# A change to a kernel

A Trainium2 kernel in Tile for eight cores. Each change is traced through the code before it is run; then its result is given, and at the end why.

## The inputs

From the reference program:

~~~python
D_MODEL = 1024
BATCH = 1
SEQ = 2048
DEPTH = 1
CTX_LEN = 256
GRID_W = 64
EXPAND = 2
MIX_WIDTH = EXPAND * D_MODEL
HGRN_WIDTH = MIX_WIDTH // 2
FOURIER_WIDTH = MIX_WIDTH - HGRN_WIDTH
HGRN_HEAD_DIM = 128
HGRN_HEADS = HGRN_WIDTH // HGRN_HEAD_DIM
FOURIER_GROUPS = 4
FOURIER_GROUP_DIM = FOURIER_WIDTH // FOURIER_GROUPS
IN_WIDTH = 5 * HGRN_WIDTH + 2 * FOURIER_WIDTH
CHUNK = 32
POS_BASE = 10000.0
EPS = 1e-6
F_MIN = 1e-6
kernel_name = "hybrid_hgrn2_fnet_prefix"
F32 = jnp.float32
_drawn_inputs = setup_float32
def setup_float32(seed: int = 0) -> dict:
    key = jax.random.key(0)
    ks = jax.random.split(key, 14)
    d = D_MODEL
    nrm = lambda k, s: jax.random.normal(k, s, dtype=F32)
    return {
        "x": nrm(ks[0], (BATCH, SEQ, d)),
        "c": nrm(ks[1], (BATCH, d)),
        "ctx": nrm(ks[2], (BATCH, CTX_LEN, d)),
        "c_ctx": nrm(ks[3], (d,)),
        "norm_w": 1.0 + 0.02 * nrm(ks[4], (DEPTH, d)),
        "w_ada": 0.5 * d ** -0.5 * nrm(ks[5], (DEPTH, d, 3 * d)),
        "b_ada": 0.01 * nrm(ks[6], (DEPTH, 3 * d)),
        "w_in": d ** -0.5 * nrm(ks[7], (DEPTH, d, IN_WIDTH)),
        "lower_bounds": 1.0 + 0.1 * nrm(ks[8], (2, DEPTH, HGRN_WIDTH)),
        "hgrn_norm_w": 1.0 + 0.02 * nrm(ks[9], (DEPTH, HGRN_WIDTH)),
        "w_fourier": FOURIER_GROUP_DIM ** -0.5 * nrm(ks[10], (DEPTH, FOURIER_GROUPS, FOURIER_GROUP_DIM, FOURIER_GROUP_DIM)),
        "b_fourier": 0.01 * nrm(ks[11], (DEPTH, FOURIER_WIDTH)),
        "w_out": MIX_WIDTH ** -0.5 * nrm(ks[12], (DEPTH, MIX_WIDTH, d)),
        "final_norm_w": 1.0 + 0.02 * nrm(ks[13], (d,)),
    }
def setup_float32(seed=0):
    import zlib
    import numpy as np
    out = dict(_drawn_inputs(seed))
    spreads = {}
    factors = {'ctx': 51.148,
     'c_ctx': 64.0,
     'norm_w': 8.0,
     'b_ada': 8.0,
     'hgrn_norm_w': 27.864,
     'b_fourier': 51.017,
     'final_norm_w': 7.815}
    for name, (base, spread) in spreads.items():
        noise = np.random.default_rng([zlib.crc32(name.encode()), seed]).standard_normal(out[name].shape)
        drawn = base * np.exp(spread * noise) if base else spread * noise
        out[name] = __import__('jax').numpy.asarray(drawn.astype(out[name].dtype))
    for name, factor in factors.items():
        out[name] = (out[name] * factor).astype(out[name].dtype)
    return out
def setup_inputs():
    return {k: jnp.asarray(v).astype(jnp.bfloat16) for k, v in setup_float32(0).items()}
~~~

## The kernel

This version passes the check below. Lines that stand in the diff are not repeated here, as marked.

~~~python
import numpy as np
# ... lines 2 to 7 stand in the diff
BF = mybir.dt.bfloat16
U8 = mybir.dt.uint8
AF = mybir.ActivationFunctionType
OP = mybir.AluOpType
ALL = ("core_a", "core_b", "hbm")
G8 = [list(range(8))]
L = 2048
D = 1024
EPS = 1e-6
F_MIN = 1e-6
LEVELS = (1, 2, 4, 8, 16)
def input_shard_spec():
    return {
        "x": (None, ALL, None),
        "ctx": (None, ALL, None),
        "w_ada": (None, None, ALL),
        "b_ada": (None, ALL),
        "hgrn_norm_w": (None, ALL),
        "b_fourier": (None, ALL),
        "w_fourier": (None, ("core_a", "core_b"), None, "hbm"),
    }
def _bf(a):
    return np.ascontiguousarray(a).astype(ml_dtypes.bfloat16)
def _pos_table():
    quarter = D // 4
    omega = np.power(10000.0, -np.arange(quarter) / quarter)
    t = np.arange(L)
    row, col = (t // 64)[:, None] * omega, (t % 64)[:, None] * omega
    return np.concatenate([np.sin(row), np.cos(row), np.sin(col), np.cos(col)], -1)
def _tables():
    out = {"pos": _bf(_pos_table())}
    a = np.arange(256)
    ang = 2 * np.pi * ((a[:, None] * a[None]) % 256) / 256
    cc = np.concatenate([np.cos(ang), np.sin(ang)], 1) / 16.0
    out["chan"] = _bf(cc.reshape(2, 128, 512).transpose(1, 0, 2))
    t = np.arange(1, 1025)
    k = np.arange(0, 1025)
    ang = 2 * np.pi * ((t[:, None] * k[None]) % L) / L
    half = np.where(t == 1024, 0.5, 1.0)[:, None]
    s = 1.0 / np.sqrt(L)
    c = np.cos(ang) * half * s
    sn = np.sin(ang) * half * s
    out["cosx"] = _bf(c[:, 1024].reshape(8, 128).T)
    out["cost"] = _bf(c[:, :1024].reshape(8, 128, 1024).transpose(1, 0, 2))
    out["sint"] = _bf(sn[:, :1024].reshape(8, 128, 1024).transpose(1, 0, 2))
    out["ident"] = _bf(np.eye(128))
    i = np.arange(128)
    ms = [(i[:, None] == i[None])]
    for h in LEVELS:
        bi, bj = i[:, None] // h, i[None] // h
        ms.append((bi // 2 == bj // 2) & (bi != bj))
    m = np.stack(ms, 0).astype(np.uint8)
    out["mask"] = np.ascontiguousarray(m.transpose(1, 0, 2))
    return out
def kernel(tc, ins, outs):
    nc = tc.nc
    out = outs[0]
    tab = {k: nc.inline_tensor(v, name="tb_" + k) for k, v in _tables().items()}
    pid = nc.sync.partition_id()
    import contextlib
    with contextlib.ExitStack() as es:
        P = es.enter_context(tc.sbuf_pool(name="p", bufs=1))
        W = es.enter_context(tc.sbuf_pool(name="w", bufs=2))
        PS = es.enter_context(tc.psum_pool(name="ps", bufs=1))
        placed = []
        def sb(shape, dt, name, a=0, b=9):
            size = int(np.prod(shape[1:])) * (4 if dt == F32 else 1 if dt == U8 else 2)
            size = -(-size // 32) * 32
            busy = sorted((o, o + z) for o, z, a_, b_ in placed if not (b_ < a or b < a_))
            off = 0
            for lo, hi in busy:
                if off + size <= lo:
                    break
                off = max(off, hi)
            placed.append((off, size, a, b))
            return P.tile(shape, dt, name=name, offset=off)
        def mm(shape=(128, 512), dt=F32, tag="mm", bufs=4):
            return PS.tile(list(shape), dt, name=tag, tag=tag, bufs=bufs)
        def vap(t, off, dims, p0=0, np_=128):
            a = t[:]
            pst = a.ap[0][0]
            return bass.AP(a.tensor, a.offset + p0 * pst + off, [[pst, np_]] + [list(d) for d in dims])
        ident = sb([128, 128], BF, "ident")
        nc.sync.dma_start(ident[:], tab["ident"][:])
        xs = sb([128, 2, D], BF, "xs", 0, 0)
        nc.sync.dma_start(xs[:], ins["x"][0].rearrange("(j p) d -> p j d", p=128))
        pos = sb([128, 2, D], BF, "pos", 0, 0)
        nc.sync.dma_start(pos[:], tab["pos"][bass.ds(pid * 256, 256), :].rearrange("(j p) d -> p j d", p=128))
        cx = sb([32, D], BF, "cx", 0, 0)
        nc.sync.dma_start(cx[:], ins["ctx"][0])
        rows = sb([29, 128], BF, "rows", 0, 0)
        nc.sync.dma_start(rows[0:8, :], ins["c"][:].flatten().rearrange("(k p) -> k p", p=128))
        nc.sync.dma_start(rows[8:16, :], ins["c_ctx"][:].rearrange("(k p) -> k p", p=128))
        nc.sync.dma_start(rows[16:24, :], ins["norm_w"][:].flatten().rearrange("(k p) -> k p", p=128))
        nc.sync.dma_start(rows[24:27, :], ins["b_ada"][:].flatten().rearrange("(k p) -> k p", p=128))
        nc.sync.dma_start(rows[27:28, :], ins["hgrn_norm_w"][:])
        nc.sync.dma_start(rows[28:29, :], ins["b_fourier"][:])
        wada = sb([128, 8, 384], BF, "wada", 0, 0)
        nc.sync.dma_start(wada[:], ins["w_ada"][0].rearrange("(k p) n -> p k n", p=128))
        wi = ins["w_in"][0].rearrange("(k p) n -> p k n", p=128)
        wu = sb([128, 8, 256], BF, "wu", 0, 1)
        uoff = (pid // 2) * 256 + 5 * 1024
        nc.sync.dma_start(wu[:], wi[:, :, bass.ds(uoff, 256)])
        wfo = sb([128, 2, 128], BF, "wfo", 0, 1)
        nc.sync.dma_start(wfo[:], ins["w_fourier"][0, 0].rearrange("(k p) n -> p k n", p=128))
        chan = sb([128, 2, 512], BF, "chan", 0, 1)
        nc.sync.dma_start(chan[:], tab["chan"][:])
        wcol = {}
        for nm, j in (("zf", 1), ("zb", 2), ("v", 0), ("q", 3), ("ga", 4), ("gf", 6)):
            wcol[nm] = sb([128, 8, 128], BF, "w_" + nm, 0, 2)
            nc.sync.dma_start(wcol[nm][:], wi[:, :, bass.ds(pid * 128 + j * 1024, 128)])
        mask = sb([128, 6, 128], U8, "mask", 0, 3)
        nc.sync.dma_start(mask[:], tab["mask"][:])
        mhalf = sb([128, 2], F32, "mhalf")
        nc.gpsimd.memset(mhalf[:], -0.5)
        def rstd_of(ss, n, np_, nm):
            t = sb([128, n], F32, nm + "_m")
            nc.vector.tensor_scalar(t[:np_], ss[:np_], 1.0 / D, EPS, OP.mult, OP.add)
            r = sb([128, n], F32, nm + "_r")
# ... lines 127 to 133 stand in the diff
            nc.scalar.activation(junk[:], xp[:, j], AF.Square, accum_out=ssx[:, j:j + 1])
        rx = rstd_of(ssx, 2, 128, "rx")
        ssc = sb([128, 1], F32, "ssc")
        nc.scalar.activation(junk[:32], cx[:], AF.Square, accum_out=ssc[:32])
        rc = rstd_of(ssc, 1, 32, "rc")
        hn = sb([128, 2, D], BF, "hn", 0, 0)
        for j in range(2):
            nc.vector.tensor_scalar(hn[:, j], xp[:, j], rx[:, j:j + 1], None, OP.mult)
        hc = sb([32, D], BF, "hc", 0, 0)
        nc.vector.tensor_scalar(hc[:], cx[:], rc[:32], None, OP.mult)
        hT = sb([128, 8, 256], BF, "hT", 0, 1)
        hcT = sb([128, 8, 32], BF, "hcT", 0, 1)
        for kk in range(4):
            t = mm((128, 2, 256), BF, "tr", 2)
            for a in range(2):
                for j in range(2):
                    nc.tensor.transpose(t[:, a, j * 128:(j + 1) * 128],
                                        hn[:, j, (2 * kk + a) * 128:(2 * kk + a + 1) * 128], ident[:])
            (nc.vector.tensor_copy if kk % 2 else nc.scalar.copy)(hT[:, 2 * kk:2 * kk + 2], t[:])
        t = mm((128, 8, 32), BF, "tr", 2)
        for k in range(8):
            nc.tensor.transpose(t[:, k], hc[:, k * 128:(k + 1) * 128], ident[:32, :32])
        nc.vector.tensor_copy(hcT[:], t[:])
        t = mm((128, 32), BF, "tr", 2)
        nc.tensor.transpose(t[:, 0:29].opt() if False else vap(t, 0, [[1, 29]]), rows[:], ident[:29, :29])
        cols = sb([128, 32], F32, "cols")
        nc.vector.tensor_copy(cols[:, 0:29], t[:, 0:29])
        sig = sb([128, 16], F32, "sig", 0, 0)
        nc.scalar.activation(sig[:], cols[:, 0:16], AF.Sigmoid)
        scb = sb([128, 2, 8], BF, "scb", 0, 0)
        nc.vector.tensor_tensor(scb[:].rearrange("p a b -> p (a b)"), sig[:], cols[:, 0:16], OP.mult)
        adaT = sb([128, 6], F32, "adaT")
        pa = mm()
        for j in range(3):
            for k in range(8):
                nc.tensor.matmul(pa[:, 2 * j:2 * j + 2], lhsT=wada[:, k, j * 128:(j + 1) * 128],
                                 rhs=scb[:, :, k], start=(k == 0), stop=(k == 7))
        for j in range(3):
            nc.vector.tensor_scalar(adaT[:, 2 * j:2 * j + 2], pa[:, 2 * j:2 * j + 2],
                                    cols[:, 24 + j:25 + j], None, OP.add)
        ada = sb([128, 24, 2], F32, "ada")
        hall = sb([128, 8, 2048], BF, "hall", 0, 1)
        hcall = sb([128, 8, 256], BF, "hcall", 0, 1)
        tile_mesh_allgather_device(tc, ada[:].rearrange("p (r j) c -> p r (j c)", r=8), adaT[:],
                                   "R p f -> S p R f", replica_groups=G8)
        tile_mesh_allgather_device(tc, hcall[:], hcT[:].rearrange("p k t -> p (k t)"),
                                   "R p f -> S p R f", replica_groups=G8)
        tile_mesh_allgather_device(tc, hall[:], hT[:].rearrange("p k t -> p (k t)"),
                                   "R p f -> S p R f", replica_groups=G8)
        smul = sb([128, 8, 2], F32, "smul")
        for c in range(2):
            nc.vector.scalar_tensor_tensor(smul[:, :, c], ada[:, 8:16, c], 1.0, cols[:, 16:24], OP.add, OP.mult)
        wuT = sb([128, 2, 1024], BF, "wuT", 1, 1)
        for c in range(2):
            for kk in range(2):
                t = mm((128, 512), BF, "tr", 2)
                for a in range(4):
                    nc.tensor.transpose(t[:, a * 128:(a + 1) * 128],
                                        wu[:, kk * 4 + a, c * 128:(c + 1) * 128], ident[:])
                (nc.vector.tensor_copy if kk % 2 else nc.scalar.copy)(
                    wuT[:, c, kk * 512:(kk + 1) * 512], t[:])
        mcs = sb([128, 2, 256], BF, "mcs", 1, 1)
        for m in range(2):
            t = mm()
            for cs in range(2):
                for k in range(2):
                    nc.tensor.matmul(t[:, cs * 128:(cs + 1) * 128],
                                     lhsT=chan[:, k, cs * 256 + m * 128: cs * 256 + (m + 1) * 128],
                                     rhs=wfo[:, k], start=(k == 0), stop=(k == 1))
            nc.vector.tensor_copy(mcs[:, m], t[:, 0:256])
        wab = sb([128, 8, 256], BF, "wab", 1, 3)
        wabn = sb([128, 8, 256], BF, "wabn", 1, 3)
        for kk in range(4):
            t = mm()
            for a in range(2):
                for m in range(2):
                    nc.tensor.matmul(t[:, a * 256:(a + 1) * 256],
                                     lhsT=wuT[:, m, (2 * kk + a) * 128:(2 * kk + a + 1) * 128],
                                     rhs=mcs[:, m], start=(m == 0), stop=(m == 1))
            nc.scalar.copy(wab[:, 2 * kk:2 * kk + 2].rearrange("p a b -> p (a b)"), t[:])
# ... lines 214 to 318 stand in the diff
                nc.tensor.matmul(t[:, 0:256], lhsT=hm[:, k, f0:f0 + 128], rhs=wab[:, k], start=(k == 0), stop=False)
# ... lines 320 to 377 stand in the diff
                    lv4 = lv[:].rearrange("p (c t) -> p c t", c=4)
# ... lines 379 to 403 stand in the diff
                    nc.scalar.copy(Sh[d_][:, c], S0[d_][:])
# ... lines 405 to 411 stand in the diff
        nc.gpsimd.memset(ones[:], 1.0 / 128)
        epsc = sb([128, 1], F32, "epsc")
# ... lines 414 to 428 stand in the diff
            nc.tensor.matmul(ms[:], lhsT=ones[:], rhs=o2[:], start=True, stop=True)
            lnv = W.tile([128, 512], F32, name="lnv")
            nc.scalar.activation(lnv[:], ms[:], AF.Ln, bias=epsc[:])
# ... lines 432 to 465 stand in the diff
        gbc = sb([128, D], F32, "gbc", 5, 6)
        for n in range(2):
            t = mm()
            for a in range(4):
                k = n * 4 + a
                dg = W.tile([128, 128], BF, name="dg")
# ... lines 472 to 498 stand in the diff
~~~

## The check

Each version is built for the chip and then run in the instruction-level simulator with its race detector on. The run must end, and the outputs must be finite and agree with the reference within bounds. A version can fail by a data race, a semaphore race, a deadlock, NaN or inf, wrong values, a read of memory that it has not written, or a refusal by the build. The simulator fills memory that was never written with NaN and refuses most reads of bytes that still belong to an earlier tile. Tile gives a tile its slot at its first write; tiles of one tag take their slots in the order in which the code first writes them, while other ready work may be reordered; a deadlock over slots is found when the kernel is built.

## Change 1, to the kernel above

~~~diff
--- before.py
+++ after.py
@@ -2,6 +2,8 @@
 import ml_dtypes
 import concourse.bass as bass
 from concourse import mybir
+from concourse.libnrt import PhysicalAddress
+from concourse import replica_groups as rgs
 from concourse.kernels.custom_comms.mesh import (
     tile_mesh_allgather_device, tile_mesh_alltoall_device)
 F32 = mybir.dt.float32
@@ -127,7 +129,7 @@
             nc.gpsimd.tensor_tensor(r[:np_], t[:np_], mhalf[:np_, 0:n], OP.pow)
             return r
         junk = sb([128, D], BF, "junk", 0, 9)
-        xp = sb([128, 2, D], F32, "xp", 0, 9)
+        xp = sb([128, 2, D], BF, "xp", 0, 9)
         nc.vector.tensor_tensor(xp[:], xs[:], pos[:], OP.add)
         ssx = sb([128, 2], F32, "ssx")
         for j in range(2):
@@ -214,105 +216,121 @@
         nc.vector.tensor_copy(wabn[:, :, 0:128], wab[:, :, 0:128])
         nc.vector.tensor_scalar(wabn[:, :, 128:256], wab[:, :, 128:256], -1.0, None, OP.mult)
         hm = sb([128, 8, L], BF, "hm", 1, 3)
-        hcm = sb([128, 8, 256], BF, "hcm", 1, 1)
         hall4 = hall[:].rearrange("p r (k t) -> p r k t", k=8)
         hcall4 = hcall[:].rearrange("p r (k t) -> p r k t", k=8)
         for k in range(8):
+            nc.vector.tensor_scalar(hm[:, k].rearrange("p (r t) -> p r t", r=8), hall4[:, :, k],
+                                    smul[:, k, 0:1], ada[:, k, 0:1], OP.mult, OP.add)
+        hcm = sb([128, 8, 256], BF, "hcm", 1, 3)
+        for k in range(8):
             nc.vector.tensor_scalar(hcm[:, k].rearrange("p (r t) -> p r t", r=8), hcall4[:, :, k],
                                     smul[:, k, 1:2], ada[:, k, 1:2], OP.mult, OP.add)
-        for k in range(8):
-            nc.vector.tensor_scalar(hm[:, k].rearrange("p (r t) -> p r t", r=8), hall4[:, :, k],
-                                    smul[:, k, 0:1], ada[:, k, 0:1], OP.mult, OP.add)
-        hr = sb([128, 8, 1024], BF, "hr", 1, 3)
-        for k in range(8):
-            nc.gpsimd.tensor_copy(hr[:, k], vap(hm, k * L + L - 1, [[-1, 1024]]))
         cost = sb([128, 8, 1024], BF, "cost", 2, 4)
         nc.sync.dma_start(cost[:], tab["cost"][:])
         sint = sb([128, 8, 1024], BF, "sint", 2, 4)
         nc.sync.dma_start(sint[:], tab["sint"][:])
         cosx = sb([128, 8], BF, "cosx", 0, 4)
         nc.sync.dma_start(cosx[:], tab["cosx"][:])
-        KT = sb([128, 2, L], BF, "KT", 2, 4)
-        QT = sb([128, 2, L], BF, "QT", 2, 4)
-        qr = sb([128, L], BF, "qr", 2, 3)
-        T1 = sb([128, 2, L], F32, "T1", 2, 3)
-        kc = sb([128, 2, 256], F32, "kc", 1, 1)
-        fc = sb([128, 2, 256], F32, "fc", 1, 1)
-        for d_, nm in enumerate(("zf", "zb")):
-            t = mm()
-            for k in range(8):
-                nc.tensor.matmul(t[:, 0:256], lhsT=wcol[nm][:, k], rhs=hcm[:, k], start=(k == 0), stop=(k == 7))
-            nc.scalar.activation(kc[:, d_], t[:, 0:256], AF.Sigmoid, scale=-1.0)
-            nc.scalar.activation(fc[:, d_], t[:, 0:256], AF.Sigmoid)
-        nc.vector.tensor_scalar(fc[:], fc[:], F_MIN, None, OP.max)
-        vc = sb([128, 2, 128], BF, "vc", 1, 1)
-        t = mm()
-        for s in range(2):
-            for k in range(8):
-                nc.tensor.matmul(t[:, s * 128:(s + 1) * 128], lhsT=hcm[:, k, s * 128:(s + 1) * 128],
-                                 rhs=wcol["v"][:, k], start=(k == 0), stop=(k == 7))
-        nc.scalar.copy(vc[:].rearrange("p a b -> p (a b)"), t[:, 0:256])
-        wsc = sb([128, 2, 256], F32, "wsc", 1, 1)
-        zero = sb([128, 256], F32, "zero", 1, 1)
-        nc.gpsimd.memset(zero[:], 0.0)
-        nc.vector.memset(wsc[:, 0, 255:256], 1.0)
-        nc.vector.memset(wsc[:, 1, 0:1], 1.0)
-        nc.vector.tensor_tensor_scan(vap(wsc, 254, [[-1, 255]]), vap(fc, 255, [[-1, 255]]), zero[:, 0:255],
-                                     1.0, OP.mult, OP.add)
-        nc.vector.tensor_tensor_scan(wsc[:, 1, 1:256], fc[:, 1, 0:255], zero[:, 0:255], 1.0, OP.mult, OP.add)
-        kwc = sb([128, 2, 256], BF, "kwc", 1, 1)
-        nc.vector.tensor_tensor(kwc[:], kc[:], wsc[:], OP.mult)
-        t = mm((128, 512), BF, "tr", 2)
-        for d_ in range(2):
-            for s in range(2):
-                nc.tensor.transpose(t[:, d_ * 256 + s * 128: d_ * 256 + (s + 1) * 128],
-                                    kwc[:, d_, s * 128:(s + 1) * 128], ident[:])
-        kwT = sb([128, 512], BF, "kwT", 1, 1)
-        nc.scalar.copy(kwT[:], t[:])
+        NT = 4
+        KT = [sb([128, 2, 512], BF, f"KT{i}", 2, 4) for i in range(NT)]
+        QT = [sb([128, 2, 512], BF, f"QT{i}", 2, 4) for i in range(NT)]
+        qr = [sb([128, 512], BF, f"qr{i}", 2, 3) for i in range(NT)]
+        PW = [sb([128, 4, 128], BF, f"PW{i}", 2, 4) for i in range(NT)]
+        v = [sb([128, 4, 128], BF, f"v{i}", 2, 4) for i in range(NT)]
+        KTT = [[sb([128, 4, 128], BF, f"KTT{d_}{i}", 2, 4) for i in range(NT)] for d_ in range(2)]
+        T128 = [sb([128, 2, 4], F32, f"T128_{i}", 2, 4) for i in range(NT)]
+        sga = [sb([128, 512], BF, f"sga{i}", 2, 4) for i in range(NT)]
+        sgf = [sb([128, 512], BF, f"sgf{i}", 2, 4) for i in range(NT)]
+        ab = [sb([128, 256], BF, f"ab{j}", 2, 4) for j in range(8)]
+        tots = {}
+        bcol = sb([128, 1], F32, "bcol")
         S0 = [sb([128, 128], F32, "Sf", 1, 4), sb([128, 128], F32, "Sb", 1, 4)]
         Sh = [sb([128, 16, 128], BF, "Shf", 4, 4), sb([128, 16, 128], BF, "Shb", 4, 4)]
-        t = mm()
-        for d_ in range(2):
-            for s in range(2):
-                nc.tensor.matmul(t[:, d_ * 128:(d_ + 1) * 128],
-                                 lhsT=kwT[:, d_ * 256 + s * 128: d_ * 256 + (s + 1) * 128],
-                                 rhs=vc[:, s], start=(s == 0), stop=(s == 1))
-        nc.vector.tensor_copy(S0[0][:], t[:, 0:128])
-        nc.vector.tensor_copy(S0[1][:], t[:, 128:256])
-        NT = 4
         def proj(nm, tt):
             t = mm()
             for k in range(8):
                 nc.tensor.matmul(t[:], lhsT=wcol[nm][:, k], rhs=hm[:, k, tt * 512:(tt + 1) * 512],
                                  start=(k == 0), stop=(k == 7))
             return t
-        for tt in range(NT):
-            sl = slice(tt * 512, (tt + 1) * 512)
-            for d_, nm in enumerate(("zf", "zb")):
-                t = proj(nm, tt)
-                nc.scalar.activation(KT[:, d_, sl], t[:], AF.Sigmoid, scale=-1.0)
-                nc.scalar.activation(T1[:, d_, sl], t[:], AF.Sigmoid)
-                nc.vector.tensor_scalar(T1[:, d_, sl], T1[:, d_, sl], F_MIN, None, OP.max)
-        for tt in range(NT):
-            sl = slice(tt * 512, (tt + 1) * 512)
-            nc.scalar.activation(qr[:, sl], proj("q", tt)[:], AF.Silu)
-        v = sb([128, 16, 128], BF, "v", 2, 4)
-        for tt in range(NT):
+        def do_z(tt, d_):
+            if d_ == 0:
+                tots[tt, 1] = W.tile([128, 2, 512], F32, name="T1", bufs=2)
+            T1 = tots[tt, 1]
+            t = proj(("zf", "zb")[d_], tt)
+            nc.scalar.activation(KT[tt][:, d_], t[:], AF.Sigmoid, scale=-1.0)
+            nc.scalar.activation(T1[:, d_], t[:], AF.Sigmoid)
+            nc.gpsimd.tensor_scalar(T1[:, d_], T1[:, d_], F_MIN, None, OP.max)
+            if d_ == 1:
+                for h in (1, 2, 4, 8, 16, 32, 64):
+                    nb = 512 // h
+                    if h == 64:
+                        tots[tt, 128] = T128[tt]
+                    else:
+                        tots[tt, 2 * h] = W.tile([128, 2, nb // 2], F32, name=f"T{2 * h}", bufs=2)
+                    src = tots[tt, h][:].rearrange("p d (i two) -> p d i two", two=2)
+                    nc.gpsimd.tensor_tensor(tots[tt, 2 * h][:], src[:, :, :, 0], src[:, :, :, 1], OP.mult)
+        def do_q(tt):
+            nc.scalar.activation(qr[tt][:], proj("q", tt)[:], AF.Silu)
+        def do_v(tt):
             t = mm()
             for a in range(4):
                 for k in range(8):
                     o0 = tt * 512 + a * 128
                     nc.tensor.matmul(t[:, a * 128:(a + 1) * 128], lhsT=hm[:, k, o0:o0 + 128],
                                      rhs=wcol["v"][:, k], start=(k == 0), stop=(k == 7))
-            nc.scalar.copy(v[:, tt * 4:(tt + 1) * 4].rearrange("p a b -> p (a b)"), t[:])
-        sga = sb([128, L], BF, "sga", 2, 4)
-        sgf = sb([128, L], BF, "sgf", 2, 4)
-        for tt in range(NT):
-            sl = slice(tt * 512, (tt + 1) * 512)
-            nc.scalar.activation(sga[:, sl], proj("ga", tt)[:], AF.Silu)
-            nc.scalar.activation(sgf[:, sl], proj("gf", tt)[:], AF.Silu)
-        ab = sb([128, 8, 256], BF, "ab", 3, 4)
-        for j in range(8):
+            nc.scalar.copy(v[tt][:].rearrange("p a b -> p (a b)"), t[:])
+        def do_g(nm, tt):
+            dst = (sga if nm == "ga" else sgf)[tt]
+            nc.scalar.activation(dst[:], proj(nm, tt)[:], AF.Silu)
+        kc = sb([128, 2, 256], F32, "kc", 1, 3)
+        fc = sb([128, 2, 256], F32, "fc", 1, 3)
+        vc = sb([128, 2, 128], BF, "vc", 1, 3)
+        wsc = sb([128, 2, 256], F32, "wsc", 1, 3)
+        zero = sb([128, 256], F32, "zero", 1, 3)
+        nc.gpsimd.memset(zero[:], 0.0)
+        nc.gpsimd.memset(wsc[:, 0, 255:256], 1.0)
+        nc.gpsimd.memset(wsc[:, 1, 0:1], 1.0)
+        kwc = sb([128, 2, 256], BF, "kwc", 1, 3)
+        kwT = sb([128, 512], BF, "kwT", 1, 3)
+        def ctx_z():
+            t = mm()
+            for d_, nm in enumerate(("zf", "zb")):
+                for k in range(8):
+                    nc.tensor.matmul(t[:, d_ * 256:(d_ + 1) * 256], lhsT=wcol[nm][:, k], rhs=hcm[:, k],
+                                     start=(k == 0), stop=(k == 7))
+            nc.scalar.activation(kc[:].rearrange("p a b -> p (a b)"), t[:], AF.Sigmoid, scale=-1.0)
+            nc.scalar.activation(fc[:].rearrange("p a b -> p (a b)"), t[:], AF.Sigmoid)
+            nc.gpsimd.tensor_scalar(fc[:], fc[:], F_MIN, None, OP.max)
+        def ctx_v():
+            t = mm()
+            for s in range(2):
+                for k in range(8):
+                    nc.tensor.matmul(t[:, s * 128:(s + 1) * 128], lhsT=hcm[:, k, s * 128:(s + 1) * 128],
+                                     rhs=wcol["v"][:, k], start=(k == 0), stop=(k == 7))
+            nc.scalar.copy(vc[:].rearrange("p a b -> p (a b)"), t[:, 0:256])
+            nc.vector.tensor_tensor_scan(vap(wsc, 254, [[-1, 255]]), vap(fc, 255, [[-1, 255]]), zero[:, 0:255],
+                                         1.0, OP.mult, OP.add)
+            nc.vector.tensor_tensor_scan(wsc[:, 1, 1:256], fc[:, 1, 0:255], zero[:, 0:255], 1.0, OP.mult, OP.add)
+            nc.gpsimd.tensor_tensor(kwc[:], kc[:], wsc[:], OP.mult)
+        def ctx_s():
+            t = mm((128, 512), BF, "tr", 2)
+            for d_ in range(2):
+                for s in range(2):
+                    nc.tensor.transpose(t[:, d_ * 256 + s * 128: d_ * 256 + (s + 1) * 128],
+                                        kwc[:, d_, s * 128:(s + 1) * 128], ident[:])
+            nc.scalar.copy(kwT[:], t[:])
+            t = mm()
+            for d_ in range(2):
+                for s in range(2):
+                    nc.tensor.matmul(t[:, d_ * 128:(d_ + 1) * 128],
+                                     lhsT=kwT[:, d_ * 256 + s * 128: d_ * 256 + (s + 1) * 128],
+                                     rhs=vc[:, s], start=(s == 0), stop=(s == 1))
+            nc.scalar.copy(S0[0][:], t[:, 0:128])
+            nc.scalar.copy(S0[1][:], t[:, 128:256])
+        hr = sb([128, 8, 1024], BF, "hr", 1, 3)
+        def do_hr(k):
+            nc.gpsimd.tensor_copy(hr[:, k], vap(hm, k * L + L - 1, [[-1, 1024]]))
+        def do_ab(j):
             t = mm()
             for k in range(8):
                 f0 = 128 * j + 1
@@ -320,58 +338,69 @@
             for k in range(8):
                 nc.tensor.matmul(t[:, 0:256], lhsT=hr[:, k, 128 * j:128 * j + 128], rhs=wabn[:, k],
                                  start=False, stop=(k == 7))
-            nc.scalar.copy(ab[:, j], t[:, 0:256])
-        t = mm()
-        for k in range(8):
-            nc.tensor.matmul(t[:, 0:1], lhsT=wab[:, k, 0:128], rhs=hm[:, k, 0:1], start=(k == 0), stop=(k == 7))
-        bcol = sb([128, 1], F32, "bcol")
-        nc.vector.tensor_scalar(bcol[:], t[:, 0:1], 1.0 / float(np.sqrt(L)), cols[:, 28:29], OP.mult, OP.add)
-        tots = {1: T1}
-        n = L
-        for h in (2, 4, 8, 16, 32, 64, 128):
-            n //= 2
-            tots[h] = sb([128, 2, n], F32, f"T{h}", 3, 4)
-        PW = sb([128, 16, 128], BF, "PW", 3, 4)
-        for tt in range(NT):
-            sl = slice(tt * 512, (tt + 1) * 512)
-            t0 = tt * 512
-            for h in (1, 2, 4, 8, 16, 32, 64):
-                nb = 512 // h
-                src = tots[h][:, :, tt * nb:(tt + 1) * nb].rearrange("p d (i two) -> p d i two", two=2)
-                nc.gpsimd.tensor_tensor(tots[2 * h][:, :, tt * nb // 2:(tt + 1) * nb // 2],
-                                        src[:, :, :, 0], src[:, :, :, 1], OP.mult)
-            nc.vector.tensor_tensor(QT[:, 0, sl], qr[:, sl], T1[:, 1, sl], OP.mult)
-            nc.vector.tensor_tensor(QT[:, 1, sl], qr[:, sl], T1[:, 0, sl], OP.mult)
-            PWt = PW[:, tt * 4:(tt + 1) * 4, :]
+            nc.scalar.copy(ab[j][:], t[:, 0:256])
+        def do_bcol():
+            t = mm()
+            for k in range(8):
+                nc.tensor.matmul(t[:, 0:1], lhsT=wab[:, k, 0:128], rhs=hm[:, k, 0:1], start=(k == 0), stop=(k == 7))
+            nc.vector.tensor_scalar(bcol[:], t[:, 0:1], 1.0 / float(np.sqrt(L)), cols[:, 28:29], OP.mult, OP.add)
+        yF = sb([128, 8, 256], BF, "yF", 2, 5)
+        yFf = yF[:].rearrange("p a b -> p (a b)")
+        pq = {}
+        def do_pe(tt):
+            pq[0] = pe = mm()
+            for j in range(8):
+                nc.tensor.matmul(pe[:], lhsT=ab[j][:, 0:128], rhs=cost[:, j, tt * 512:(tt + 1) * 512],
+                                 start=(j == 0), stop=(j == 7))
+        def do_qo(tt):
+            pe, qo = pq[0], mm()
+            for j in range(8):
+                nc.tensor.matmul(qo[:], lhsT=ab[j][:, 128:256], rhs=sint[:, j, tt * 512:(tt + 1) * 512],
+                                 start=(j == 0), stop=(j == 7))
+            qs = W.tile([128, 512], F32, name="t1")
+            nc.scalar.copy(qs[:], qo[:])
+            nc.vector.scalar_tensor_tensor(yFf[:, tt * 512:(tt + 1) * 512], pe[:], bcol[:], qs[:], OP.add, OP.subtract)
+            s0 = 1 if tt == 0 else 0
+            nn = 512 - s0
+            nc.vector.scalar_tensor_tensor(vap(yF, L - tt * 512 - s0, [[-1, nn]]), pe[:, s0:512], bcol[:],
+                                           qs[:, s0:512], OP.add, OP.add)
+        def do_ylast():
+            t = mm()
+            for j in range(8):
+                nc.tensor.matmul(t[:, 0:1], lhsT=ab[j][:, 0:128], rhs=cosx[:, j:j + 1], start=(j == 0), stop=(j == 7))
+            nc.vector.tensor_scalar(yFf[:, 1024:1025], t[:, 0:1], bcol[:], None, OP.add)
+            for tt in range(NT):
+                sl = slice(tt * 512, (tt + 1) * 512)
+                nc.vector.tensor_tensor(yFf[:, sl], yFf[:, sl], sgf[tt][:], OP.mult)
+        def scan_tile(tt):
+            K, Q, T1 = KT[tt], QT[tt], tots[tt, 1]
+            nc.vector.tensor_tensor(Q[:, 0], qr[tt][:], T1[:, 1], OP.mult)
+            nc.vector.tensor_tensor(Q[:, 1], qr[tt][:], T1[:, 0], OP.mult)
             def put(li, ps):
-                nc.vector.copy_predicated(PWt, mask[:, li:li + 1].to_broadcast([128, 4, 128]),
+                nc.vector.copy_predicated(PW[tt][:], mask[:, li:li + 1].to_broadcast([128, 4, 128]),
                                           ps[:].rearrange("p (c t) -> p c t", c=4))
             lv = mm(tag="lv", bufs=2)
             for c in range(4):
-                o0 = t0 + c * 128
+                cs = slice(c * 128, (c + 1) * 128)
                 for d_ in range(2):
-                    nc.tensor.matmul(lv[:, c * 128:(c + 1) * 128], lhsT=KT[:, d_, o0:o0 + 128],
-                                     rhs=qr[:, o0:o0 + 128], start=(d_ == 0), stop=(d_ == 1))
+                    nc.tensor.matmul(lv[:, cs], lhsT=K[:, d_, cs], rhs=qr[tt][:, cs], start=(d_ == 0), stop=(d_ == 1))
             put(0, lv)
-            def update(h):
-                nb = 512 // (2 * h)
-                n = L // h
-                act_k = vap(KT, t0, [[2 * h, nb], [L + h, 2], [1, h]])
-                act_q = vap(QT, t0, [[2 * h, nb], [L + h, 2], [1, h]])
-                b0 = t0 // h
-                tk = vap(tots[h], b0 + 1, [[2, nb], [n - 1, 2], [0, h]])
-                tq = vap(tots[h], n + b0 + 1, [[2, nb], [-n - 1, 2], [0, h]])
-                nc.vector.tensor_tensor(act_k, act_k, tk, OP.mult)
-                nc.vector.tensor_tensor(act_q, act_q, tq, OP.mult)
             for li, h in enumerate((1, 2, 4, 8, 16, 32, 64)):
+                yield
                 lv = mm(tag="lv", bufs=2)
                 for c in range(4):
-                    o0 = t0 + c * 128
+                    o0 = c * 128
                     dims = [[2 * h, 64 // h], [1, h]]
-                    nc.tensor.matmul(vap(lv, c * 128 + h, dims), lhsT=KT[:, 0, o0:o0 + 128],
-                                     rhs=vap(QT, L + o0 + h, dims), start=True, stop=True)
-                    nc.tensor.matmul(vap(lv, c * 128, dims), lhsT=KT[:, 1, o0:o0 + 128],
-                                     rhs=vap(QT, o0, dims), start=True, stop=True)
+                    nc.tensor.matmul(vap(lv, o0 + h, dims), lhsT=K[:, 0, o0:o0 + 128],
+                                     rhs=vap(Q, 512 + o0 + h, dims), start=True, stop=True)
+                    nc.tensor.matmul(vap(lv, o0, dims), lhsT=K[:, 1, o0:o0 + 128],
+                                     rhs=vap(Q, o0, dims), start=True, stop=True)
+                nb, n = 512 // (2 * h), 512 // h
+                Th = tots[tt, h]
+                act_k = vap(K, 0, [[2 * h, nb], [512 + h, 2], [1, h]])
+                act_q = vap(Q, 0, [[2 * h, nb], [512 + h, 2], [1, h]])
+                nc.vector.tensor_tensor(act_k, act_k, vap(Th, 1, [[2, nb], [n - 1, 2], [0, h]]), OP.mult)
+                nc.vector.tensor_tensor(act_q, act_q, vap(Th, n, [[2, nb], [-n + 1, 2], [0, h]]), OP.mult)
                 if h <= 16:
                     put(li + 1, lv)
                 else:
@@ -379,25 +408,54 @@
                     for i in range(128 // h):
                         pr = slice(h * i, h * i + h)
                         js = slice(h * (i ^ 1), h * (i ^ 1) + h)
-                        nc.scalar.copy(PWt[pr, :, js], lv4[pr, :, js])
-                update(h)
+                        nc.scalar.copy(PW[tt][pr, :, js], lv4[pr, :, js])
+            yield
+            for d_ in range(2):
+                t = mm((128, 512), BF, "tr", 2)
+                for a in range(4):
+                    nc.tensor.transpose(t[:, a * 128:(a + 1) * 128], K[:, d_, a * 128:(a + 1) * 128], ident[:])
+                nc.scalar.copy(KTT[d_][tt][:].rearrange("p a b -> p (a b)"), t[:])
+        def weave(tiles, items):
+            gens = [scan_tile(t) for t in tiles]
+            n = 9 * len(tiles)
+            done, at = 0, 0
+            for i in range(n):
+                next(gens[i % len(gens)], None)
+                want = (i + 1) * sum(c for c, _ in items) / n
+                while at < len(items) and done + items[at][0] / 2 <= want:
+                    done += items[at][0]
+                    items[at][1]()
+                    at += 1
+            for c, f in items[at:]:
+                f()
+        def I(cost_, f, *a):
+            return (cost_, lambda: f(*a))
+        for tt in (0, 3):
+            for d_ in range(2):
+                do_z(tt, d_)
+        do_q(0)
+        do_q(3)
+        weave((0, 3), [I(21, do_z, 1, 0), I(21, do_z, 1, 1), I(21, do_z, 2, 0), I(21, do_z, 2, 1), I(21, ctx_z),
+                       I(21, do_q, 1), I(21, do_q, 2), I(10, ctx_v)]
+              + [I(0, do_hr, k) for k in range(8)]
+              + [I(21, do_v, t) for t in (0, 3)] + [I(8, ctx_s)])
+        weave((1, 2), [I(21, do_v, t) for t in (1, 2)] + [I(1, do_bcol)]
+              + [I(22, do_ab, j) for j in range(8)]
+              + [I(21, do_g, "gf", t) for t in range(4)]
+              + [I(21, do_pe, 0), I(21, do_qo, 0), I(21, do_pe, 1), I(21, do_qo, 1), I(1, do_ylast)]
+              + [I(21, do_g, "ga", t) for t in range(4)])
         wo = sb([128, 16, D], BF, "wo", 4, 9)
         nc.sync.dma_start(wo[:], ins["w_out"][0].rearrange("(k p) n -> p k n", p=128))
         fw = sb([128, D], BF, "fw", 4, 9)
         nc.sync.dma_start(fw[:], ins["final_norm_w"][:].partition_broadcast(128))
-        KTT = [sb([128, 16, 128], BF, "KTf", 4, 4), sb([128, 16, 128], BF, "KTb", 4, 4)]
+        yFa = sb([128, 8, 256], BF, "yFa", 4, 6)
+        tile_mesh_alltoall_device(tc, yFa[:], yF[:], replica_groups=G8)
         for step in range(NT):
             for d_ in range(2):
                 tt = step if d_ == 0 else NT - 1 - step
-                t = mm((128, 512), BF, "tr", 2)
-                for a in range(4):
-                    o0 = tt * 512 + a * 128
-                    nc.tensor.transpose(t[:, a * 128:(a + 1) * 128], KT[:, d_, o0:o0 + 128], ident[:])
-                nc.scalar.copy(KTT[d_][:, tt * 4:(tt + 1) * 4].rearrange("p a b -> p (a b)"), t[:])
                 dS = mm()
                 for a in range(4):
-                    c = tt * 4 + a
-                    nc.tensor.matmul(dS[:, a * 128:(a + 1) * 128], lhsT=KTT[d_][:, c], rhs=v[:, c],
+                    nc.tensor.matmul(dS[:, a * 128:(a + 1) * 128], lhsT=KTT[d_][tt][:, a], rhs=v[tt][:, a],
                                      start=True, stop=True)
                 for a in (range(4) if d_ == 0 else range(3, -1, -1)):
                     c = tt * 4 + a
@@ -405,7 +463,7 @@
                     if (d_, c) in ((0, 15), (1, 0)):
                         continue
                     nxt = W.tile([128, 128], F32, name=f"St{d_}", bufs=2)
-                    nc.vector.scalar_tensor_tensor(nxt[:], S0[d_][:], tots[128][:, d_, c:c + 1],
+                    nc.vector.scalar_tensor_tensor(nxt[:], S0[d_][:], T128[tt][:, d_, a:a + 1],
                                                    dS[:, a * 128:(a + 1) * 128], OP.mult, OP.add)
                     S0[d_] = nxt
         ones = sb([128, 128], BF, "ones")
@@ -414,15 +472,12 @@
         nc.gpsimd.memset(epsc[:], EPS)
         yA = sb([128, 8, 256], BF, "yA", 4, 5)
         for tt in range(NT):
-            sl = slice(tt * 512, (tt + 1) * 512)
             t = mm()
             for a in range(4):
-                c = tt * 4 + a
                 ts_ = slice(a * 128, (a + 1) * 128)
-                o0 = c * 128
-                nc.tensor.matmul(t[:, ts_], lhsT=v[:, c], rhs=PW[:, c], start=True, stop=False)
-                nc.tensor.matmul(t[:, ts_], lhsT=Sh[0][:, c], rhs=QT[:, 1, o0:o0 + 128], start=False, stop=False)
-                nc.tensor.matmul(t[:, ts_], lhsT=Sh[1][:, c], rhs=QT[:, 0, o0:o0 + 128], start=False, stop=True)
+                nc.tensor.matmul(t[:, ts_], lhsT=v[tt][:, a], rhs=PW[tt][:, a], start=True, stop=False)
+                nc.tensor.matmul(t[:, ts_], lhsT=Sh[0][:, tt * 4 + a], rhs=QT[tt][:, 1, ts_], start=False, stop=False)
+                nc.tensor.matmul(t[:, ts_], lhsT=Sh[1][:, tt * 4 + a], rhs=QT[tt][:, 0, ts_], start=False, stop=True)
             o2 = W.tile([128, 512], BF, name="o2")
             nc.scalar.activation(o2[:], t[:], AF.Square)
             ms = mm()
@@ -432,34 +487,9 @@
             rs = lnv
             nc.scalar.activation(rs[:], lnv[:], AF.Exp, scale=-0.5)
             t1 = W.tile([128, 512], F32, name="t1")
-            nc.vector.scalar_tensor_tensor(t1[:], t[:], cols[:, 27:28], sga[:, sl], OP.mult, OP.mult)
+            nc.vector.scalar_tensor_tensor(t1[:], t[:], cols[:, 27:28], sga[tt][:], OP.mult, OP.mult)
             nc.vector.tensor_tensor(yA[:, 2 * tt:2 * tt + 2].rearrange("p a b -> p (a b)"), t1[:], rs[:], OP.mult)
-        yF = sb([128, 8, 256], BF, "yF", 4, 5)
-        yFf = yF[:].rearrange("p a b -> p (a b)")
-        ysp = sb([128, L], BF, "ysp", 4, 4)
-        for tt in range(2):
-            pe, qo = mm(), mm()
-            for j in range(8):
-                nc.tensor.matmul(pe[:], lhsT=ab[:, j, 0:128], rhs=cost[:, j, tt * 512:(tt + 1) * 512],
-                                 start=(j == 0), stop=(j == 7))
-            for j in range(8):
-                nc.tensor.matmul(qo[:], lhsT=ab[:, j, 128:256], rhs=sint[:, j, tt * 512:(tt + 1) * 512],
-                                 start=(j == 0), stop=(j == 7))
-            qs = W.tile([128, 512], F32, name="t1")
-            nc.scalar.copy(qs[:], qo[:])
-            nc.vector.scalar_tensor_tensor(ysp[:, tt * 512:(tt + 1) * 512], pe[:], bcol[:], qs[:], OP.add, OP.subtract)
-            s0 = 1 if tt == 0 else 0
-            nn = 512 - s0
-            nc.vector.scalar_tensor_tensor(vap(ysp, L - tt * 512 - s0, [[-1, nn]]), pe[:, s0:512], bcol[:],
-                                           qs[:, s0:512], OP.add, OP.add)
-        t = mm()
-        for j in range(8):
-            nc.tensor.matmul(t[:, 0:1], lhsT=ab[:, j, 0:128], rhs=cosx[:, j:j + 1], start=(j == 0), stop=(j == 7))
-        nc.vector.tensor_scalar(ysp[:, 1024:1025], t[:, 0:1], bcol[:], None, OP.add)
-        nc.vector.tensor_tensor(yFf, ysp[:], sgf[:], OP.mult)
-        yFa = sb([128, 8, 256], BF, "yFa", 5, 6)
         yAa = sb([128, 8, 256], BF, "yAa", 5, 6)
-        tile_mesh_alltoall_device(tc, yFa[:], yF[:], replica_groups=G8)
         tile_mesh_alltoall_device(tc, yAa[:], yA[:], replica_groups=G8)
         onef = sb([128, 128], BF, "onef", 5, 6)
         nc.gpsimd.memset(onef[:], 1.0)
@@ -472,27 +502,47 @@
                 nc.vector.tensor_scalar(dg[:], ident[:], ada[:, 16 + k, 0:1], None, OP.mult)
                 nc.tensor.matmul(t[:, a * 128:(a + 1) * 128], lhsT=onef[:], rhs=dg[:], start=True, stop=True)
             nc.scalar.copy(gbc[:, n * 512:(n + 1) * 512], t[:])
-        fin = sb([128, 2, D], BF, "fin", 6, 9)
+        fin = [sb([128, D], BF, f"fin{j}", 6, 9) for j in range(2)]
+        fall = [sb([128, 7, D], BF, f"fall{j}", 5, 9) for j in range(2)]
+        opt = {}
         for j in range(2):
-            res = sb([128, D], F32, f"res{j}", 6, 9)
             for n in range(2):
-                ns = slice(n * 512, (n + 1) * 512)
-                t = mm()
-                for i, (y, b0) in enumerate(((yFa, 8), (yAa, 0))):
+                opt[j, n] = t = mm()
+                for r in range(8):
+                    nc.tensor.matmul(t[:], lhsT=yFa[:, r, j * 128:(j + 1) * 128],
+                                     rhs=wo[:, 8 + r, n * 512:(n + 1) * 512], start=(r == 0), stop=False)
+        with tc.collective(replica_groups=G8, shared_outs=[f[:] for f in fall], sems=2) as cc:
+            for j in range(2):
+                res = sb([128, D], F32, f"res{j}", 6, 9)
+                for n in range(2):
+                    ns = slice(n * 512, (n + 1) * 512)
+                    t = opt[j, n]
                     for r in range(8):
-                        nc.tensor.matmul(t[:], lhsT=y[:, r, j * 128:(j + 1) * 128], rhs=wo[:, b0 + r, ns],
-                                         start=(i == 0 and r == 0), stop=(i == 1 and r == 7))
-                nc.vector.tensor_tensor(res[:, ns], t[:], gbc[:, ns], OP.mult)
-                nc.vector.tensor_tensor(res[:, ns], res[:, ns], xp[:, j, ns], OP.add)
-            ss = W.tile([128, 1], F32, name="ss")
-            nc.scalar.activation(junk[:], res[:], AF.Square, accum_out=ss[:])
-            tm = W.tile([128, 1], F32, name="tm")
-            nc.vector.tensor_scalar(tm[:], ss[:], 1.0 / D, EPS, OP.mult, OP.add)
-            rr = W.tile([128, 1], F32, name="rr")
-            nc.gpsimd.tensor_tensor(rr[:], tm[:], mhalf[:, 0:1], OP.pow)
-            nc.vector.scalar_tensor_tensor(fin[:, j], res[:], rr[:], fw[:], OP.mult, OP.mult)
-        fall = sb([128, 8, 2 * D], BF, "fall", 7, 9)
-        tile_mesh_allgather_device(tc, fall[:], fin[:].rearrange("p j d -> p (j d)"), "R p f -> S p R f",
-                                   replica_groups=G8)
-        fr = fall[:].rearrange("p r (j d) -> p (r j) d", j=2)
-        nc.sync.dma_start(out[0].rearrange("(m p) d -> p m d", p=128), fr)
+                        nc.tensor.matmul(t[:], lhsT=yAa[:, r, j * 128:(j + 1) * 128], rhs=wo[:, r, ns],
+                                         start=False, stop=(r == 7))
+                    nc.vector.tensor_tensor(res[:, ns], t[:], gbc[:, ns], OP.mult)
+                    nc.vector.tensor_tensor(res[:, ns], res[:, ns], xp[:, j, ns], OP.add)
+                ss = W.tile([128, 1], F32, name="ss")
+                nc.scalar.activation(junk[:], res[:], AF.Square, accum_out=ss[:])
+                tm = W.tile([128, 1], F32, name="tm")
+                nc.vector.tensor_scalar(tm[:], ss[:], 1.0 / D, EPS, OP.mult, OP.add)
+                rr = W.tile([128, 1], F32, name="rr")
+                nc.gpsimd.tensor_tensor(rr[:], tm[:], mhalf[:, 0:1], OP.pow)
+                nc.vector.scalar_tensor_tensor(fin[j][:], res[:], rr[:], fw[:], OP.mult, OP.mult)
+                for arm in tc.SwitchCoreId([mybir.EngineType.Pool], n=128):
+                    me = arm.logical % 8
+                    phys = [rgs.logical_to_physical_core_id(arm.logical - me + r, arm.pa.node_id) for r in range(8)]
+                    if me:
+                        dst = PhysicalAddress.from_phys(phys[0], arm.pa.node_id)
+                        cc.remote_dma(fall[j][:, me - 1], fin[j][:], remote_sem=cc.sems[j], pid=dst.pnc,
+                                      routing_id=dst.rid,
+                                      dma_engine_mask=rgs.get_dma_mask_from_physical(phys[me], phys[0]))
+                    else:
+                        if j == 0:
+                            cc.wait_entry_barrier(synchronizes=[f[:] for f in fall])
+                        n_in = sum(bin(rgs.get_dma_mask_from_physical(phys[r], phys[0])).count("1")
+                                   for r in range(1, 8))
+                        cc.wait_inc(cc.sems[j], n_in, acquire=[fall[j][:]])
+                orow = out[0].rearrange("(r j p) d -> j p r d", j=2, p=128)[j]
+                nc.sync.dma_start(orow[:, 0], fin[j][:])
+                nc.sync.dma_start(orow[:, 1:8], fall[j][:])
~~~

### Trace

1. The diff, in order.
   - Imports of `PhysicalAddress` and `rgs`; `xp` becomes BF, 4096 bytes.
   - `hcm` lives 1 to 3, and `hm` is computed before it. KT, QT, qr, PW, v, KTT, T128, sga and sgf are split per 512 columns, and ab per j.
   - T1 to T64 become W tags with two slots. The context work, `hr` and the projections become functions.
   - `yF` gets its gate in `do_ylast`. The level scan becomes a generator with new `vap` offsets, and `weave` interleaves it with items.
   - The `yF` alltoall moves before the state loop. `opt` holds four mm tiles early.
   - The last allgather becomes `remote_dma` into `fall` on logical core 0, with two semaphores.

2. `xp` in BF: VectorE writes it, ScalarE squares it, and the residual add reads it. It costs bf16 rounding only. All readers index `[:, j]` as before, so this closes.

3. Is there room? First fit, in bytes: phase 0 and the gathered `hall`, `hcall` end at 91040, `smul` at 91104.
   - `hm` takes 91104–123872. `cost` and `sint` take 54176–86944, over `hall`. PW takes 86944–91040, over `hcall`.
   - v, KTT, sga and sgf run from 123904 to 144384, and the last six ab tiles to 147456. S0 ends at 148512, the context buffers at 158240, `hr` at 174624, `yF` at 178720, `epsc` at 179008.
   - `wo` needs 32768 and takes exactly the old `hm` range. The two `fall` tiles (14336 each) fit in 54176–82848.
   - W per slot: T1 to T64 make 8128, t1 2048, lnv 2048, o2 1024, dg 256, St 1024, small tiles 96. That is 14624, or 29248 for two.
   - The sum is 208256 against about 212,800 usable. It fits by about 4,500 bytes, as far as printed allocations show.

4. Do reused ranges collide in program order? `hm` is last read by `do_g("ga", 3)`, before `wo` is loaded. `Sh` lies over qr0, last read in the first weave, and over `wab` and `wabn`, whose last reads are in the second weave. `yFa` and `fw` lie over `wcol`, also done by then. `fall` lies over `cost` and `sint`, read by `do_pe` and `do_qo`. Each old use precedes the new first write.

5. Can the T slots deadlock? Tiles 0 and 3 take both T1 slots. The first weave has total cost 207 over 18 trips, 11.5 a trip.
   - Trip 0 issues `do_z(1, 0)`, since 10.5 <= 11.5. Its T1 needs the slot of tile 0, whose last reader is the h=1 update emitted in trip 2.
   - That update needs K, Q, T1 of tile 0 and the lv matmuls. lv has its own two slots, freed by `put` on VectorE up to h=16 and by the ScalarE copies at h=32 and h=64. It does not need the waiting T1.
   - Trip 2 issues `do_z(1, 1)`; its T64 waits for tile 0's h=64 read, near trip 14. Tile 0's own T tiles were built before the weave, so nothing there points back. Ready work may pass the waiting write, so no cycle forms.

6. PSUM: mm 4, tr 2, lv 2 make eight banks. In `ctx_z` the group for zb starts after all eight zf matmuls, so clearing the bank's bits does not break an open sum. `opt` takes all four mm slots after `gbc` has finished with its own, and no later line asks for mm. Each `opt` tile opens with `start=(r == 0)` and closes on `yAa` at r 7.

7. GpSimd gets `tensor_scalar` on T1 and fc, memsets and `kwc`; all operands are SBUF. The `hr` copies read `hm` after its writers. `wsc` columns 255 and 0 are memset before the scans and `kwc`. These are legal and written.

8. The level loop: do the new offsets select the same factors as the old ones? Old, at `t0 = 0`: `tk` starts at 1 with [n-1, 2], so d=0 gives direction 0, block 2i+1, and d=1 gives index n+2i, direction 1, block 2i. New: `vap(Th, 1, [[2, nb], [n - 1, 2], [0, h]])`, with n = 512/h the row of the per-tile `Th`. Same selection, so `act_k` closes.

9. The query side. Old: `tq = vap(tots[h], n + b0 + 1, [[2, nb], [-n - 1, 2], [0, h]])`. d=0 gives n+2i+1, direction 1, odd block; d=1 gives 2i, direction 0, even block. New: `vap(Th, n, [[2, nb], [-n + 1, 2], [0, h]])`. d=0 gives n+2i, direction 1, even block; d=1 gives 2i+1, direction 0, odd block.
   - `act_q` is unchanged in form: d=0 is Q[0] at even block i, d=1 is Q[1] at odd block (512 + h + 2hi).
   - First trip, h=1, n=512, i=0: old Q[0] element 0 takes T1[1] element 1, and Q[1] element 1 takes T1[0] element 0. New, they take T1[1] element 0 and T1[0] element 1.
   - Middle, h=8, n=64, i=3: Q[1] block 7 took T8[0] block 6, and now takes block 7. Last, h=64, n=8, i=3: Q[1] block 7 takes block 7 rather than 6.

10. Does another change compensate? The start is `Q[:, 0] = qr * T1[:, 1]` and `Q[:, 1] = qr * T1[:, 0]`, as before. Q[1] at token 1 therefore holds q·f(1) already. To cover a block of two it must gain f(0), but the new line multiplies f(1) again. The products `src[:, :, :, 0] * src[:, :, :, 1]` are unchanged. The neighbour's decay is lost and the own block's counted twice, in both directions and at all seven levels.

11. What does it reach? The next level's lv matmuls read Q, so PW is wrong from h=2 on. The final matmuls with `Sh` read QT, so the state term is wrong as well. Indices stay within [2, n] (largest 2n-2), so there is no stray read. Decays lie between F_MIN and 1, so values stay finite. The RMS norm cannot undo errors that vary by channel and token, and `hgrn_norm_w` is scaled by 27.864.

12. The ending: peers send `fin[j]` into slot `me - 1`, and core 0 waits on `cc.sems[j]` for the sum of the mask bits of seven senders. Slots 0 to 6 map to `orow[:, 1:8]`, and `fin` goes to row 0, correct for core 0. Other cores also copy their `fall`, which no printed line fills there. How the shared outputs and those cores' outputs are treated is not printed, so this stays a lesser doubt.

13. Weighing: step 9 is certain on every schedule and gives finite wrong numbers. The unfilled `fall` on other cores would be a read of unwritten bytes only if checked there. The space margin is thin but positive. The forecast is wrong values from the query factor's block index.

Verdict before the run: it gives wrong values (chance of passing: 5 in 100).

### Result

The version read memory that it had not written, or went out of bounds.

~~~text
concourse.bass_interp.WorkerFailure: Worker process crashed during simulation: 2 (exit code 1), 4 (exit code 1), 5 (exit code 1), 6 (exit code 1), 8 (exit code 1)
Worker 2 raised RuntimeError: Attempt to read data for sbuf tensor fall0_1828 (id: 205) accessed memory that's potentially conflicting with
- cost_347 (line 85, id: 49)
(The other workers' errors are in this exception's `raised`, and on stderr.)
~~~

## Why change 1 failed

Another version passed the same check. Against the failing version:

~~~diff
--- before.py
+++ after.py
@@ -400,7 +400,7 @@
                 act_k = vap(K, 0, [[2 * h, nb], [512 + h, 2], [1, h]])
                 act_q = vap(Q, 0, [[2 * h, nb], [512 + h, 2], [1, h]])
                 nc.vector.tensor_tensor(act_k, act_k, vap(Th, 1, [[2, nb], [n - 1, 2], [0, h]]), OP.mult)
-                nc.vector.tensor_tensor(act_q, act_q, vap(Th, n, [[2, nb], [-n + 1, 2], [0, h]]), OP.mult)
+                nc.vector.tensor_tensor(act_q, act_q, vap(Th, n + 1, [[2, nb], [-n - 1, 2], [0, h]]), OP.mult)
                 if h <= 16:
                     put(li + 1, lv)
                 else:
@@ -529,7 +529,8 @@
                 rr = W.tile([128, 1], F32, name="rr")
                 nc.gpsimd.tensor_tensor(rr[:], tm[:], mhalf[:, 0:1], OP.pow)
                 nc.vector.scalar_tensor_tensor(fin[j][:], res[:], rr[:], fw[:], OP.mult, OP.mult)
-                for arm in tc.SwitchCoreId([mybir.EngineType.Pool], n=128):
+                orow = out[0].rearrange("(r j p) d -> j p r d", j=2, p=128)[j]
+                for arm in tc.SwitchCoreId([mybir.EngineType.Pool, mybir.EngineType.SP], n=128):
                     me = arm.logical % 8
                     phys = [rgs.logical_to_physical_core_id(arm.logical - me + r, arm.pa.node_id) for r in range(8)]
                     if me:
@@ -543,6 +544,5 @@
                         n_in = sum(bin(rgs.get_dma_mask_from_physical(phys[r], phys[0])).count("1")
                                    for r in range(1, 8))
                         cc.wait_inc(cc.sems[j], n_in, acquire=[fall[j][:]])
-                orow = out[0].rearrange("(r j p) d -> j p r d", j=2, p=128)[j]
-                nc.sync.dma_start(orow[:, 0], fin[j][:])
-                nc.sync.dma_start(orow[:, 1:8], fall[j][:])
+                        nc.sync.dma_start(orow[:, 0], fin[j][:])
+                        nc.sync.dma_start(orow[:, 1:8], fall[j][:])
~~~

The reported read is the output copy `nc.sync.dma_start(orow[:, 1:8], fall[j][:])`. It stands after the `SwitchCoreId` block, so all eight cores issue it. The only writer of `fall` is `cc.remote_dma(fall[j][:, me - 1], fin[j][:], ...)`, whose `dst` is always `phys[0]`. The announced arrival, `cc.wait_inc`, is in the `else` arm. `cc.wait_inc` declares a count but writes no data. The other cores are padded to the largest total, which brings no data.

On a core with `me` nonzero nothing ever writes its own `fall`. By the trace's offsets `fall0` covers 54176 to 68512 and `cost` 54176 to 70560, so the read meets bytes still belonging to `cost`, the pair the message names. The rule comes from the stated check; the missing writer from the code.

Hunks 2 and 3 add `mybir.EngineType.SP` to the switch and move both copies into the arm with `wait_inc`. Only logical core 0 then reads `fall`, which its peers fill. That cures it.

On a chip the other cores would copy old `cost` and `sint` bytes to their `out` (not run). Whether that output is used is not printed, so harm is unclear. The trace's other fault, the query factor's block, is real by the arithmetic, did not show in this run, and is absent from the passing version.

The trace in hindsight. Step 12 found the place and let it go: "Other cores also copy their `fall`, which no printed line fills there." It then called this "a lesser doubt", and step 13 made it depend on whether the other cores' outputs are compared. That condition was assumed. The stated check refuses the read itself, on any core, before an output is compared, so this fault comes ahead of wrong values in the ranking.

Step 4's "Each old use precedes the new first write" settles only the order: on seven cores nothing ever writes data into `fall`. The printed `dst = PhysicalAddress.from_phys(phys[0], arm.pa.node_id)` and the indentation of the two `nc.sync.dma_start` lines, outside the `for arm` loop, show it. Step 3 had already placed `fall` over `cost`.

Steps 8 to 10 recount correctly: with `vap(Th, n, [[2, nb], [-n + 1, 2], [0, h]])` the query takes its own block. That fault would show only when the outputs are compared.

To carry over. When an all-cores gather becomes sends to one core, check on each receiving and non-receiving core who writes the buffer before every read left outside the per-core arms; most reads of bytes still owned by an earlier tile stop the run before any output is compared.
